# A change to a kernel

A Trainium2 kernel in Tile. Each change is traced through the code before it is run; then its result is given, and at the end why.

## The reference

~~~python
import numpy as np
def setup_inputs():
    B, S, H = (8, 2048, 2560)
    return {'scores': np.random.randn(B, S, S).astype(np.float32), 'values': np.random.randn(B, S, H).astype(np.float32)}
def reference(scores, values):
    best_j = np.argmax(scores, axis=2)
    B, S, H = values.shape
    b_idx = np.arange(B)[:, None]
    gathered = values[b_idx, best_j, :].copy()
    out = np.zeros_like(values)
    np.add.at(out, (b_idx, best_j, slice(None)), gathered)
    return out.astype(np.float32)
import numpy as _np_drawn
_drawn = setup_inputs
def setup_inputs():
    _np_drawn.random.seed(108825833)
    return _drawn()
~~~

## The kernel

This version passes the check below.

~~~python
from contextlib import ExitStack
import concourse.bass as bass
import concourse.tile as tile
from concourse import bass_utils, mybir
from concourse._compat import with_exitstack
FP32 = mybir.dt.float32
BF16 = mybir.dt.bfloat16
INT32 = mybir.dt.int32
P = 128
@with_exitstack
def kernel_body(
    ctx: ExitStack,
    tc: tile.TileContext,
    scores: bass.AP,
    values: bass.AP,
    out: bass.AP,
):
    nc = tc.nc
    B, S, S2 = scores.shape
    _, _, H = values.shape
    assert S == S2
    NT = S // P
    CH = min(512, S)
    NC = S // CH
    NB = 8
    BIG = float(1 << 24)
    values_flat = values.rearrange("b s h -> (b s) h")
    consts = ctx.enter_context(tc.tile_pool(name="consts", bufs=1))
    spool = ctx.enter_context(tc.tile_pool(name="spool", bufs=7))
    mpool = ctx.enter_context(tc.tile_pool(name="mpool", bufs=4))
    small = ctx.enter_context(tc.tile_pool(name="small", bufs=4))
    cntp = ctx.enter_context(tc.tile_pool(name="cntp", bufs=2))
    idxp = ctx.enter_context(tc.tile_pool(name="idxp", bufs=2))
    psum_c = ctx.enter_context(tc.tile_pool(name="psum_c", bufs=1, space=bass.MemoryType.PSUM))
    psum_t = ctx.enter_context(tc.tile_pool(name="psum_t", bufs=2, space=bass.MemoryType.PSUM))
    ones_bf = consts.tile([P, 1], BF16)
    nc.vector.memset(ones_bf[:], 1.0)
    ident1 = consts.tile([1, 1], FP32)
    nc.vector.memset(ident1[:], 1.0)
    iota_i = consts.tile([P, NT], INT32)
    nc.gpsimd.iota(iota_i[:], pattern=[[P, NT]], base=0, channel_multiplier=1)
    iota_f = consts.tile([P, NT], FP32)
    nc.vector.tensor_copy(iota_f[:], iota_i[:])
    vbig = consts.tile([P, NB * H], FP32)
    nc.vector.memset(vbig[:], 0.0)
    vslot = 0
    for b in range(B):
        cnt_chunks = []
        for c in range(NC):
            cnt_psum = psum_c.tile([1, CH], FP32, name=f"cnt_psum{c}")
            cnt_chunks.append(cnt_psum)
        for t in range(NT):
            s_tile = spool.tile([P, S], FP32)
            nc.sync.dma_start(out=s_tile[:], in_=scores[b, t * P:(t + 1) * P, :])
            negmax = small.tile([P, 1], FP32)
            nc.vector.tensor_reduce(
                out=negmax[:],
                in_=s_tile[:],
                axis=mybir.AxisListType.X,
                op=mybir.AluOpType.max,
                negate=True,
            )
            mask = mpool.tile([P, S], BF16)
            nc.scalar.activation(
                out=mask[:],
                in_=s_tile[:],
                func=mybir.ActivationFunctionType.Sign,
                bias=negmax[:, 0:1],
                scale=1.0,
            )
            for c in range(NC):
                nc.tensor.matmul(
                    out=cnt_chunks[c][:],
                    lhsT=ones_bf[:],
                    rhs=mask[:, c * CH:(c + 1) * CH],
                    start=(t == 0),
                    stop=(t == NT - 1),
                )
        counts_row = small.tile([1, S], FP32)
        for c in range(NC):
            nc.vector.tensor_copy(
                out=counts_row[0:1, c * CH:(c + 1) * CH], in_=cnt_chunks[c][:]
            )
        cnt_t_psum = psum_t.tile([P, NT], FP32)
        for t in range(NT):
            nc.tensor.transpose(
                out=cnt_t_psum[:, t:t + 1],
                in_=counts_row[0:1, t * P:(t + 1) * P],
                identity=ident1[:],
            )
        cnt_sb = cntp.tile([P, NT], FP32)
        nc.vector.tensor_scalar_add(cnt_sb[:], cnt_t_psum[:], float(S))
        m0big = idxp.tile([P, NT], FP32, name="m0big")
        nc.vector.tensor_scalar(
            out=m0big[:],
            in0=cnt_sb[:],
            scalar1=0.0,
            scalar2=BIG,
            op0=mybir.AluOpType.is_equal,
            op1=mybir.AluOpType.mult,
        )
        idx_f = idxp.tile([P, NT], FP32, name="idx_f")
        nc.vector.scalar_tensor_tensor(
            out=idx_f[:],
            in0=m0big[:],
            scalar=float(b * S),
            in1=iota_f[:],
            op0=mybir.AluOpType.add,
            op1=mybir.AluOpType.add,
        )
        idx_i = idxp.tile([P, NT], INT32, name="idx_i")
        nc.vector.tensor_copy(idx_i[:], idx_f[:])
        for t in range(NT):
            v_tile = vbig[:, vslot * H:(vslot + 1) * H]
            vslot = (vslot + 1) % NB
            nc.gpsimd.indirect_dma_start(
                out=v_tile,
                out_offset=None,
                in_=values_flat[:, :],
                in_offset=bass.IndirectOffsetOnAxis(ap=idx_i[:, t:t + 1], axis=0),
                bounds_check=B * S - 1,
                oob_is_err=False,
            )
            if t % 8 < 3:
                nc.vector.tensor_scalar(
                    out=v_tile,
                    in0=v_tile,
                    scalar1=cnt_sb[:, t:t + 1],
                    scalar2=None,
                    op0=mybir.AluOpType.mult,
                )
            else:
                nc.scalar.activation(
                    out=v_tile,
                    in_=v_tile,
                    func=mybir.ActivationFunctionType.Copy,
                    bias=0.0,
                    scale=cnt_sb[:, t:t + 1],
                )
            nc.sync.dma_start(out=out[b, t * P:(t + 1) * P, :], in_=v_tile)
_INS = ['scores', 'values']
_OUTS = [((8, 2048, 2560), 'float32')]
def kernel(**inputs):
    import numpy as _np
    import concourse.bacc as _bacc
    import concourse.tile as _tile
    from concourse import mybir as _mybir
    from concourse.bass_utils import run_bass_kernel_spmd as _run
    nc = _bacc.Bacc("TRN2", target_bir_lowering=False, num_devices=1)
    arrays, args = {}, []
    for name in _INS:
        a = _np.ascontiguousarray(inputs[name])
        if a.dtype.kind in "iu":
            a = a.astype(_np.int64)
        arrays[f"in_{name}_dram"] = a
        args.append(nc.dram_tensor(f"in_{name}_dram", a.shape, _mybir.dt.from_np(a.dtype), kind="ExternalInput").ap())
    for i, (shape, dtype) in enumerate(_OUTS):
        dt = _mybir.dt.from_np(_np.dtype(dtype))
        args.append(nc.dram_tensor(f"out_{i}_dram", shape, dt, kind="ExternalOutput").ap())
    with _tile.TileContext(nc) as tc:
        kernel_body(tc, *args)
    r = _run(nc, [arrays], core_ids=[0])
    got = tuple(r.results[0][f"out_{i}_dram"] for i in range(len(_OUTS)))
    return got[0]
~~~

## The check

Each version is built for the chip and then run in the instruction-level simulator with its race detector on. The run must end, and the outputs must be finite and agree with the reference within bounds. A version can fail by a data race, a semaphore race, a deadlock, NaN or inf, wrong values, a read of memory that it has not written, or a refusal by the build. The simulator fills memory that was never written with NaN and refuses most reads of bytes that still belong to an earlier tile. Tile gives a tile its slot at its first write; tiles of one tag take their slots in the order in which the code first writes them, while other ready work may be reordered; a deadlock over slots is found when the kernel is built. The race detector takes semaphore waits and drains, with what follows from them, as order. Queue order serves between TensorE's matmuls and transposes, except in the row-tile case below; on another engine it does not order a compute instruction's write after an earlier compute instruction's read, whatever the distance. It also counts as data races, when nothing orders them, two engines on one PSUM bank and 32-partition quadrant, reads included; two matmuls from different row tiles of one tiling mode into one bank and quadrant; and two Pool instructions in which different Q7 cores both read or both write the same 16 partitions, the cores being counted from each operand's start partition. A wait on an engine's compute instruction covers its earlier compute instructions. Most reads of SBUF or PSUM bytes last written under another tensor's name are refused, padding included.

## Change 1, to the kernel above

~~~diff
--- before.py
+++ after.py
@@ -1,3 +1,4 @@
+import copy
 from contextlib import ExitStack
 import concourse.bass as bass
 import concourse.tile as tile
@@ -6,7 +7,22 @@
 FP32 = mybir.dt.float32
 BF16 = mybir.dt.bfloat16
 INT32 = mybir.dt.int32
+U32 = mybir.dt.uint32
+ALU = mybir.AluOpType
 P = 128
+def copy_rows(nc, out, in_, idx, bound):
+    eng = nc.gpsimd
+    n, h = in_.shape
+    src = eng.lower_ap_dma(in_, for_indirect_dma=True)[0]
+    dst = eng.lower_ap_dma(out, for_indirect_dma=True)[0]
+    ind = eng.lower_ap_dma(idx, for_indirect_dma=True)
+    dst = copy.replace(dst, dynamic_ap_info=mybir.DynamicAccessPatternInfo(
+        actual_ap=[[h, n], [1, h]], indirect_dim_max_index=out.shape[0],
+        offset_expr=[mybir.DynamicAccessPatternOffsetExpr(
+            aff_expr=mybir.DynamicAccessPatternOffsetExprAffExpr(arg_id=1, kind="IndirectArgId"), coef=h)]))
+    ins = mybir.InstDMACopy(name=nc.get_next_instruction_name(), engine=mybir.EngineType.Pool, queue="qPoolDynamic",
+                            mode="Copy", oob_is_err=False, ins=[src, ind[0], mybir.RegisterAccess(regref=bound.name, dtype=mybir.dt.int32)], outs=[dst])
+    return eng.add_instruction(ins)
 @with_exitstack
 def kernel_body(
     ctx: ExitStack,
@@ -20,124 +36,73 @@
     _, _, H = values.shape
     assert S == S2
     NT = S // P
-    CH = min(512, S)
-    NC = S // CH
-    NB = 8
+    last_row = nc.gpsimd.to_reg(B * S - 1)
     BIG = float(1 << 24)
     values_flat = values.rearrange("b s h -> (b s) h")
+    out_flat = out.rearrange("b s h -> (b s) h")
     consts = ctx.enter_context(tc.tile_pool(name="consts", bufs=1))
-    spool = ctx.enter_context(tc.tile_pool(name="spool", bufs=7))
-    mpool = ctx.enter_context(tc.tile_pool(name="mpool", bufs=4))
+    spool = ctx.enter_context(tc.tile_pool(name="spool", bufs=8))
+    vpool = ctx.enter_context(tc.tile_pool(name="vpool", bufs=6))
     small = ctx.enter_context(tc.tile_pool(name="small", bufs=4))
-    cntp = ctx.enter_context(tc.tile_pool(name="cntp", bufs=2))
     idxp = ctx.enter_context(tc.tile_pool(name="idxp", bufs=2))
-    psum_c = ctx.enter_context(tc.tile_pool(name="psum_c", bufs=1, space=bass.MemoryType.PSUM))
-    psum_t = ctx.enter_context(tc.tile_pool(name="psum_t", bufs=2, space=bass.MemoryType.PSUM))
-    ones_bf = consts.tile([P, 1], BF16)
-    nc.vector.memset(ones_bf[:], 1.0)
-    ident1 = consts.tile([1, 1], FP32)
-    nc.vector.memset(ident1[:], 1.0)
+    psum_c = ctx.enter_context(tc.tile_pool(name="psum_c", bufs=2, space=bass.MemoryType.PSUM))
     iota_i = consts.tile([P, NT], INT32)
     nc.gpsimd.iota(iota_i[:], pattern=[[P, NT]], base=0, channel_multiplier=1)
-    iota_f = consts.tile([P, NT], FP32)
-    nc.vector.tensor_copy(iota_f[:], iota_i[:])
-    vbig = consts.tile([P, NB * H], FP32)
-    nc.vector.memset(vbig[:], 0.0)
-    vslot = 0
+    row_f = consts.tile([P, NT], FP32)
+    nc.vector.tensor_copy(row_f[:], iota_i[:])
+    lane_i = consts.tile([P, P], INT32)
+    nc.gpsimd.iota(lane_i[:], pattern=[[1, P]], base=0, channel_multiplier=0)
+    lane_f = consts.tile([P, P], FP32)
+    nc.vector.tensor_copy(lane_f[:], lane_i[:])
+    zrow = consts.tile([P, H], FP32)
+    nc.vector.memset(zrow[:], 0.0)
     for b in range(B):
-        cnt_chunks = []
-        for c in range(NC):
-            cnt_psum = psum_c.tile([1, CH], FP32, name=f"cnt_psum{c}")
-            cnt_chunks.append(cnt_psum)
+        cnt_ps = psum_c.tile([P, NT], FP32)
         for t in range(NT):
             s_tile = spool.tile([P, S], FP32)
             nc.sync.dma_start(out=s_tile[:], in_=scores[b, t * P:(t + 1) * P, :])
-            negmax = small.tile([P, 1], FP32)
-            nc.vector.tensor_reduce(
-                out=negmax[:],
-                in_=s_tile[:],
-                axis=mybir.AxisListType.X,
-                op=mybir.AluOpType.max,
-                negate=True,
-            )
-            mask = mpool.tile([P, S], BF16)
-            nc.scalar.activation(
-                out=mask[:],
-                in_=s_tile[:],
-                func=mybir.ActivationFunctionType.Sign,
-                bias=negmax[:, 0:1],
-                scale=1.0,
-            )
-            for c in range(NC):
-                nc.tensor.matmul(
-                    out=cnt_chunks[c][:],
-                    lhsT=ones_bf[:],
-                    rhs=mask[:, c * CH:(c + 1) * CH],
-                    start=(t == 0),
-                    stop=(t == NT - 1),
-                )
-        counts_row = small.tile([1, S], FP32)
-        for c in range(NC):
-            nc.vector.tensor_copy(
-                out=counts_row[0:1, c * CH:(c + 1) * CH], in_=cnt_chunks[c][:]
-            )
-        cnt_t_psum = psum_t.tile([P, NT], FP32)
+            mx = small.tile([P, 8], FP32)
+            nc.vector.max(out=mx[:], in_=s_tile[:])
+            am = small.tile([P, 8], U32)
+            nc.vector.max_index(out=am[:], in_max=mx[:], in_values=s_tile[:])
+            lo = small.tile([P, 1], U32)
+            nc.vector.tensor_single_scalar(out=lo[:], in_=am[:, 0:1], scalar=P - 1, op=ALU.bitwise_and)
+            hi = small.tile([P, 1], U32)
+            nc.vector.tensor_single_scalar(out=hi[:], in_=am[:, 0:1], scalar=7, op=ALU.logical_shift_right)
+            oh_lo = small.tile([P, P], BF16)
+            nc.vector.tensor_scalar(out=oh_lo[:], in0=lane_f[:], scalar1=lo[:, 0:1], scalar2=None, op0=ALU.is_equal)
+            oh_hi = small.tile([P, NT], BF16)
+            nc.vector.tensor_scalar(out=oh_hi[:], in0=lane_f[:, 0:NT], scalar1=hi[:, 0:1], scalar2=None, op0=ALU.is_equal)
+            nc.tensor.matmul(out=cnt_ps[:], lhsT=oh_lo[:], rhs=oh_hi[:], start=(t == 0), stop=(t == NT - 1))
+        cnt = idxp.tile([P, NT], FP32)
+        nc.vector.tensor_copy(cnt[:], cnt_ps[:])
+        def row_list(name, op, c):
+            big = idxp.tile([P, NT], FP32, name=name + "_big")
+            nc.vector.tensor_scalar(out=big[:], in0=cnt[:], scalar1=c, scalar2=BIG, op0=op, op1=ALU.mult)
+            rf = idxp.tile([P, NT], FP32, name=name + "_f")
+            nc.vector.scalar_tensor_tensor(out=rf[:], in0=big[:], scalar=float(b * S), in1=row_f[:], op0=ALU.add, op1=ALU.add)
+            ri = idxp.tile([P, NT], INT32, name=name + "_i")
+            nc.vector.tensor_copy(ri[:], rf[:])
+            return ri
+        one_i = row_list("one", ALU.not_equal, 1.0)
+        zero_i = row_list("zero", ALU.is_gt, 0.0)
+        many_i = row_list("many", ALU.is_lt, 2.0)
         for t in range(NT):
-            nc.tensor.transpose(
-                out=cnt_t_psum[:, t:t + 1],
-                in_=counts_row[0:1, t * P:(t + 1) * P],
-                identity=ident1[:],
-            )
-        cnt_sb = cntp.tile([P, NT], FP32)
-        nc.vector.tensor_scalar_add(cnt_sb[:], cnt_t_psum[:], float(S))
-        m0big = idxp.tile([P, NT], FP32, name="m0big")
-        nc.vector.tensor_scalar(
-            out=m0big[:],
-            in0=cnt_sb[:],
-            scalar1=0.0,
-            scalar2=BIG,
-            op0=mybir.AluOpType.is_equal,
-            op1=mybir.AluOpType.mult,
-        )
-        idx_f = idxp.tile([P, NT], FP32, name="idx_f")
-        nc.vector.scalar_tensor_tensor(
-            out=idx_f[:],
-            in0=m0big[:],
-            scalar=float(b * S),
-            in1=iota_f[:],
-            op0=mybir.AluOpType.add,
-            op1=mybir.AluOpType.add,
-        )
-        idx_i = idxp.tile([P, NT], INT32, name="idx_i")
-        nc.vector.tensor_copy(idx_i[:], idx_f[:])
-        for t in range(NT):
-            v_tile = vbig[:, vslot * H:(vslot + 1) * H]
-            vslot = (vslot + 1) % NB
+            v_tile = vpool.tile([P, H], FP32)
             nc.gpsimd.indirect_dma_start(
-                out=v_tile,
-                out_offset=None,
-                in_=values_flat[:, :],
-                in_offset=bass.IndirectOffsetOnAxis(ap=idx_i[:, t:t + 1], axis=0),
-                bounds_check=B * S - 1,
-                oob_is_err=False,
-            )
-            if t % 8 < 3:
-                nc.vector.tensor_scalar(
-                    out=v_tile,
-                    in0=v_tile,
-                    scalar1=cnt_sb[:, t:t + 1],
-                    scalar2=None,
-                    op0=mybir.AluOpType.mult,
-                )
-            else:
-                nc.scalar.activation(
-                    out=v_tile,
-                    in_=v_tile,
-                    func=mybir.ActivationFunctionType.Copy,
-                    bias=0.0,
-                    scale=cnt_sb[:, t:t + 1],
-                )
-            nc.sync.dma_start(out=out[b, t * P:(t + 1) * P, :], in_=v_tile)
+                out=v_tile[:], out_offset=None, in_=values_flat[:, :],
+                in_offset=bass.IndirectOffsetOnAxis(ap=many_i[:, t:t + 1], axis=0),
+                bounds_check=B * S - 1, oob_is_err=False)
+            copy_rows(nc, out_flat[:, :], values[b, t * P:(t + 1) * P, :], one_i[:, t:t + 1], last_row)
+            nc.gpsimd.indirect_dma_start(
+                out=out_flat[:, :], out_offset=bass.IndirectOffsetOnAxis(ap=zero_i[:, t:t + 1], axis=0),
+                in_=zrow[:], in_offset=None,
+                bounds_check=B * S - 1, oob_is_err=False)
+            nc.scalar.activation(out=v_tile[:], in_=v_tile[:], func=mybir.ActivationFunctionType.Copy, bias=0.0, scale=cnt[:, t:t + 1])
+            nc.gpsimd.indirect_dma_start(
+                out=out_flat[:, :], out_offset=bass.IndirectOffsetOnAxis(ap=many_i[:, t:t + 1], axis=0),
+                in_=v_tile[:], in_offset=None,
+                bounds_check=B * S - 1, oob_is_err=False)
 _INS = ['scores', 'values']
 _OUTS = [((8, 2048, 2560), 'float32')]
 def kernel(**inputs):
~~~

### Trace

1. Hunks in order.
 - Header: adds `copy`, `U32`, `ALU`, and `copy_rows`, a hand-built Pool DMA (DRAM rows to indexed DRAM rows).
 - Pools: `spool` goes to 8 buffers. `vpool` (6 buffers) is new. `mpool`, `cntp` and `psum_t` go. `psum_c` has 2 buffers.
 - Constants: `vbig` and its memset go. `row_f`, `lane_i`, `lane_f` and `zrow` come in. Register `last_row` = 16383.
 - Counting: `max`, `max_index`, the `lo`/`hi` split, two one-hot tiles, and one matmul into `cnt_ps` [128,16].
 - Lists: `one_i`, `zero_i`, `many_i` from `cnt`.
 - Output: gather by `many_i`, direct copy by `one_i`, zero scatter by `zero_i`, ACT scaling of `v_tile`, scatter by `many_i`.

2. Space. Per partition, `spool` takes 8*8192 = 65536 bytes, `vpool` 6*10240 = 61440, and `zrow` 10240. The small tiles add a few KiB. The total stays near 140 KiB, far below 208 KiB. PSUM holds two one-bank tiles. Space is fine.

3. Is the count correct? `oh_lo[p, m]` is 1 where the argmax of score row p has low 7 bits m. `oh_hi[p, n]` is 1 where argmax >> 7 = n. The matmul gives `cnt_ps[m, n]` = number of rows with argmax n*128+m. For argmax 2047, lo = 127 and hi = 15, both inside the one-hot widths. `row_f[p, t]` = 128t + p, the same layout. Values 0 and 1 are exact in BF16 and the sum is FP32. The arithmetic is right.

4. Accumulation group. `start=(t == 0)` clears the bits for the bank on four quadrants, and t = 1..15 add. No other group is in that bank: batch b+1 uses the other buffer, and batch b+2 must wait for `tensor_copy(cnt[:], cnt_ps[:])` of batch b. Vector reads the PSUM only after t = 15 through Tile's dependency. Nothing overlaps.

5. Operand legality. `max_index` writes 8 U32 values, and `bitwise_and` with 127 and the shift by 7 work on raw U32. `lo` and `hi` serve as U32 pointer scalars beside an FP32 `lane_f`. The Trainium skill page on DVE scalar operands states that a pointer scalar is read at its own dtype and converted to fp32, so 0..127 compares exactly. A stricter builder check cannot be seen in the printed lines. The small tags have four buffers each and every use ends within its own trip, so no slot cycle forms.

6. Lists. With cnt = 1, `one` gives big = 0 and index b*2048 + row. With cnt = 0, `zero` gives big = 0. With cnt = 3, `many` gives 3 < 2 false, so 0. In every other case the index is at least 16777216, above 16383, and the row is skipped. Every output row falls in exactly one list: for b = 7, t = 15, p = 127 the index is 14336+2047 = 16383, just within bounds. Coverage of `out` is complete.

7. `copy_rows`. The source is `values[b, t*P:(t+1)*P, :]`, 128 rows of 2560. The destination is row index * 2560 through `arg_id=1`, which is `ind[0]`, second in `ins`. The bound register is written once at the top on the Pool engine. `dst` comes from lowering the whole `out_flat`, so the later scatters, which also name the whole of `out_flat`, overlap it for dependency tracking. How `add_instruction` records this is not in the printed lines. The rows actually touched by the three lists are disjoint, so even without an order the bytes do not meet. A row of count 1 takes `values` unchanged, which equals 1 * value.

8. Who writes `v_tile` before ACT reads it? The lines are `v_tile = vpool.tile([P, H], FP32)`, then the gather with `many_i[:, t:t + 1]` and `oob_is_err=False`, then `nc.scalar.activation(out=v_tile[:], in_=v_tile[:], ...)`. The gather writes only partitions whose index is in bounds, the rows with count at least 2. The argmax of 2048 random rows over 2048 columns leaves count near Poisson(1), so about 26 percent of rows, some 34 of 128 partitions, are gathered. About 94 partitions receive nothing.

9. First trip, b = 0, t = 0: slot 0 of `vpool` is fresh. Nothing memsets it, since `nc.vector.memset(vbig[:], 0.0)` was removed and the new memset covers `zrow` only. The ACT reads all 128 partitions by 2560, so some 94 partitions are never-written memory, filled with NaN. The same holds for t = 1..5 in slots 1 to 5.

10. Does a later trip change that? At t = 6 slot 0 is taken again under a new tile. Partitions skipped by this gather still hold what the in-place activation of the t = 0 tile wrote. The ACT then reads bytes that the earlier tile left there. In the old code `vbig` was one tile kept for the whole kernel and zeroed once, so skipped rows held its own finite bytes; the new tile per trip loses both properties.

11. Could it be harmless? The final scatter uses `many_i` again, so skipped partitions never reach `out`, and the output values would be finite and right. The scaled garbage is dropped. The read itself still occurs over the full tile, and no schedule supplies those bytes.

12. Remaining places. `zrow` is memset in full before the zero scatter. Gather, ACT and the final scatter are a true chain on `v_tile`, ordered by Tile's semaphores. The slot is reused only after that scatter completes.

13. Forecast. The full-width activation on a partly gathered `v_tile` reads unwritten memory on its first trip and an earlier tile's bytes from t = 6, on every schedule. That ranks above any doubt about the hand-built DMA or the U32 scalars. It may be reported as NaN on the way, but the fault is an unwritten read. The expected outcome is a refusal of that read.

Verdict before the run: it reads memory that it has not written, or goes out of bounds (chance of passing: 10 in 100).

### Result

The version produced NaN or inf.

~~~text
NonfiniteError: v_tile_346 has 243200 nan elements, 74.21875%
~~~

## Trying a fix

Steps 8 to 10 found this fault: the 243200 NaN elements of `v_tile_346` are 95 partitions of 2560, 74.21875% of 128, which the gather skipped. The repair must supply finite bytes; tiles zeroed once and kept do so, without a memset per trip.

~~~diff
--- before.py
+++ after.py
@@ -43,5 +43,5 @@
     consts = ctx.enter_context(tc.tile_pool(name="consts", bufs=1))
     spool = ctx.enter_context(tc.tile_pool(name="spool", bufs=8))
-    vpool = ctx.enter_context(tc.tile_pool(name="vpool", bufs=6))
+    vpool = ctx.enter_context(tc.tile_pool(name="vpool", bufs=1))
     small = ctx.enter_context(tc.tile_pool(name="small", bufs=4))
     idxp = ctx.enter_context(tc.tile_pool(name="idxp", bufs=2))
@@ -57,4 +57,9 @@
     zrow = consts.tile([P, H], FP32)
     nc.vector.memset(zrow[:], 0.0)
+    v_tiles = []
+    for i in range(6):
+        v_keep = vpool.tile([P, H], FP32, name=f"v_keep{i}")
+        nc.vector.memset(v_keep[:], 0.0)
+        v_tiles.append(v_keep)
     for b in range(B):
         cnt_ps = psum_c.tile([P, NT], FP32)
@@ -89,5 +94,5 @@
         many_i = row_list("many", ALU.is_lt, 2.0)
         for t in range(NT):
-            v_tile = vpool.tile([P, H], FP32)
+            v_tile = v_tiles[(b * NT + t) % 6]
             nc.gpsimd.indirect_dma_start(
                 out=v_tile[:], out_offset=None, in_=values_flat[:, :],
~~~

Six named tiles with one buffer each take the same 61440 bytes per partition and live for the whole kernel. Skipped partitions hold zeros or earlier finite rows, multiplied by a count of 0 or 1, so they stay finite, and the scatter drops them. Tile orders each gather after the previous scatter's read. The main remaining risk is the hand-built copy and the ordering of its writes to `out`, which the early stop may have hidden. Chance of passing: 77 in 100.

The patched version passed the check.

The pass confirms that zeroed, kept tiles cure the unwritten read, and that no second fault in the hand-built copy or its writes to `out` stops the simulator run; the patched version was not run on a chip. Six buffers stay, and a gather still follows its buffer's previous scatter. The price is six memsets at the start. A memset of the fresh tile before each gather was another place.

## Why change 1 failed

A tile that an activation reads in full must hold finite bytes in full; an indirect DMA writes only the rows in bounds. The persistent `vbig`, zeroed once, gave the passing kernel those bytes.

The rule comes from the check's statement and the message. On a chip (not run) there is no such check: the activation works per partition and the last scatter uses the same `many_i`, so leftover bytes never reach `out`.

The trace in hindsight. Steps 8 and 9 decided it. The form of the report was missed: step 13's "The expected outcome is a refusal of that read" is false, since the report was `NonfiniteError`, a form that the same step had allowed on the way.

The read at slot reuse in step 10 was not tested: no run got past the first fault with fresh tiles. The doubts about the U32 scalars in step 5 and the hand-built DMA in step 7 are settled for the simulator by the patched version, which keeps both and passes.

To carry over. Where an indirect gather with `oob_is_err=False` can skip partitions that a later instruction still reads, check that those bytes were written first, above all when a persistent, zeroed buffer is replaced by a fresh tile per trip.
